# A change to a kernel

A Trainium2 kernel in Tile. Each change is traced through the code before it is run; then its result is given, and at the end why.

## The inputs

From the reference program:

~~~python
D_MODEL = 1024
BATCH = 1
SEQ = 256
DEPTH = 2
D_MIX = D_MODEL
D_ATTN = D_MIX // 2
D_POOL = D_MIX - D_ATTN
N_HEADS = 8
HEAD_DIM = D_ATTN // N_HEADS
ROT_DIM = HEAD_DIM // 4
ROPE_THETA = 500000.0
MOBA_BLOCK = 256
MOBA_TOPK = 3
Q_CHUNK = 32
POOL_WINDOWS = (2, 4, 8, 16)
N_POOL_GROUPS = len(POOL_WINDOWS)
POOL_GROUP = D_POOL // N_POOL_GROUPS
D_IN = 3 * D_ATTN + D_POOL
N_EXPERTS = 16
N_EXPERT_GROUPS = 4
EXPERTS_PER_GROUP = N_EXPERTS // N_EXPERT_GROUPS
TOP_K = 2
D_EXPERT = 512
DEEPNORM_ALPHA = (2 * DEPTH) ** 0.25
DEEPNORM_BETA = (8 * DEPTH) ** -0.25
N_MOD = 6
LN_EPS = 1e-5
NEG_INF = -1e30
kernel_name = "hymba_moba_pool_grouped_moe_deepnorm"
_drawn_inputs = setup_inputs
def setup_inputs(seed: int = 0) -> dict:
    key = jax.random.key(seed)
    ks = jax.random.split(key, 20)
    f32 = jnp.float32
    nrm = lambda k, shape, s: jax.random.normal(k, shape, f32) * s
    x = jax.random.normal(ks[0], (BATCH, SEQ, D_MODEL), f32)
    c = jax.random.normal(ks[1], (BATCH, D_MODEL), f32)
    w_mod = nrm(ks[2], (DEPTH, D_MODEL, N_MOD * D_MODEL), 0.5 * D_MODEL ** -0.5)
    b_mod = nrm(ks[3], (DEPTH, N_MOD * D_MODEL), 0.02)
    w_in = nrm(ks[4], (DEPTH, D_MODEL, D_IN), D_MODEL ** -0.5)
    col_scale = jnp.concatenate([jnp.ones((2 * D_ATTN,), f32),
                                 jnp.full((D_ATTN,), DEEPNORM_BETA, f32),
                                 jnp.ones((D_POOL,), f32)])
    w_in = w_in * col_scale
    w_pool = nrm(ks[5], (DEPTH, N_POOL_GROUPS, POOL_GROUP, POOL_GROUP), POOL_GROUP ** -0.5 * DEEPNORM_BETA)
    pool_scale = 1.0 + nrm(ks[6], (DEPTH, D_POOL), 0.1)
    w_out = nrm(ks[7], (DEPTH, D_MIX, D_MODEL), D_MIX ** -0.5 * DEEPNORM_BETA)
    ln1_g = 1.0 + nrm(ks[8], (DEPTH, D_MODEL), 0.05)
    ln1_b = nrm(ks[9], (DEPTH, D_MODEL), 0.02)
    w_router = nrm(ks[10], (D_MODEL, N_EXPERTS), D_MODEL ** -0.5)
    router_bias = nrm(ks[11], (N_EXPERTS,), 0.01)
    w_gate = nrm(ks[12], (DEPTH, N_EXPERTS, D_MODEL, D_EXPERT), D_MODEL ** -0.5)
    w_up = nrm(ks[13], (DEPTH, N_EXPERTS, D_MODEL, D_EXPERT), D_MODEL ** -0.5)
    w_down = nrm(ks[14], (DEPTH, N_EXPERTS, D_EXPERT, D_MODEL), D_EXPERT ** -0.5 * DEEPNORM_BETA)
    ln2_g = 1.0 + nrm(ks[15], (DEPTH, D_MODEL), 0.05)
    ln2_b = nrm(ks[16], (DEPTH, D_MODEL), 0.02)
    return {"x": x, "c": c, "w_mod": w_mod, "b_mod": b_mod, "w_in": w_in,
            "w_pool": w_pool, "pool_scale": pool_scale, "w_out": w_out,
            "ln1_g": ln1_g, "ln1_b": ln1_b, "w_router": w_router,
            "router_bias": router_bias, "w_gate": w_gate, "w_up": w_up,
            "w_down": w_down, "ln2_g": ln2_g, "ln2_b": ln2_b}
def setup_inputs(seed=0):
    import zlib
    import numpy as np
    out = dict(_drawn_inputs(seed))
    spreads = {}
    factors = {'b_mod': 3.182, 'pool_scale': 6.646}
    for name, (base, spread) in spreads.items():
        noise = np.random.default_rng([zlib.crc32(name.encode()), seed]).standard_normal(out[name].shape)
        drawn = base * np.exp(spread * noise) if base else spread * noise
        out[name] = __import__('jax').numpy.asarray(drawn.astype(out[name].dtype))
    for name, factor in factors.items():
        out[name] = (out[name] * factor).astype(out[name].dtype)
    return out
~~~

## The kernel

This version passes the check below.

~~~python
import math
from contextlib import ExitStack
import concourse.bass as bass
import concourse.tile as tile
from concourse import mybir
from concourse._compat import with_exitstack
F = mybir.dt.float32
BF = mybir.dt.bfloat16
FR = mybir.dt.float32r
I32 = mybir.dt.int32
AF = mybir.ActivationFunctionType
OP = mybir.AluOpType
AX = mybir.AxisListType
D = 1024
S = 256
DEPTH = 2
NH = 8
DH = 64
NE = 16
DE = 512
CAP = 64
NPAIR = NE // 2
WINDOWS = (2, 4, 8, 16)
ALPHA = (2 * DEPTH) ** 0.25
EPS = 1e-5
NEG = -1e30
NS = 20
SCRATCH = 2048
OFF = 1000.0
class Stream:
    def __init__(self, nc, pool, limit):
        self.nc, self.pool, self.limit = nc, pool, limit
        self.items, self.tiles = [], {}
        self.issued = 0
        self.live = 0
    def add(self, key, src):
        self.items.append((key, src))
    def pump(self):
        while self.issued < len(self.items) and self.live < self.limit:
            key, src = self.items[self.issued]
            self.issued += 1
            if callable(src):
                src()
                continue
            t = self.pool.tile([128, 2048], F, name="wr")
            v = t[:, 0:src.shape[1] * src.shape[2]].rearrange("p (a b) -> p a b", a=src.shape[1])
            self.nc.sync.dma_start(v, src)
            self.tiles[key] = v
            self.live += 1
    def allow(self, limit):
        self.limit = limit
        self.pump()
    def get(self, key):
        return self.tiles[key]
    def free(self, key):
        del self.tiles[key]
        self.live -= 1
        self.pump()
@with_exitstack
def tile_trunk(ctx, tc, x, c, w_mod, b_mod, w_in, w_pool, pool_scale, w_out, ln1_g, ln1_b,
               w_router, router_bias, w_gate, w_up, w_down, ln2_g, ln2_b, rope_t, out):
    nc = tc.nc
    V, A, P, T = nc.vector, nc.scalar, nc.gpsimd, nc.tensor
    const = ctx.enter_context(tc.tile_pool(name="const", bufs=1))
    ring = ctx.enter_context(tc.tile_pool(name="ring", bufs=NS))
    big = ctx.enter_context(tc.tile_pool(name="big", bufs=1))
    s2p = ctx.enter_context(tc.tile_pool(name="s2p", bufs=7))
    prt = ctx.enter_context(tc.tile_pool(name="prt", bufs=1))
    s1p = ctx.enter_context(tc.tile_pool(name="s1p", bufs=3))
    tiny = ctx.enter_context(tc.tile_pool(name="tiny", bufs=2))
    psp = ctx.enter_context(tc.tile_pool(name="psp", bufs=8, space=bass.MemoryType.PSUM))
    ctx.enter_context(tc.manual_schedule())
    def ps():
        return psp.tile([128, 512], F, name="ps")
    def slot(dt=F):
        return ring.tile([128, 2048], dt, name="wr")
    def s2(n=512):
        return s2p.tile([128, 512], F, name="s2")[:, :n]
    st = Stream(nc, ring, 4)
    def add_mod(l, v):
        for q in range(4):
            st.add(("m", l, v, q), w_mod[l].rearrange("(p k) n -> p k n", k=8)
                   [:, 2 * q:2 * q + 2, v * D:(v + 1) * D])
    def add_in(l):
        w = w_in[l].rearrange("(k p) n -> p k n", p=128)
        for q in range(4):
            st.add(("in", l, "qk", q), w[:, 2 * q:2 * q + 2, 0:D])
        for i, nm in ((3, "p"), (2, "v")):
            for q in range(2):
                st.add(("in", l, nm, q), w[:, 4 * q:4 * q + 4, i * 512:(i + 1) * 512])
    def add_out(l):
        for q in (2, 3, 0, 1):
            st.add(("out", l, q), w_out[l].rearrange("(k p) n -> p k n", p=128)[:, 2 * q:2 * q + 2, :])
    def pieces(nm, i):
        last = i == NPAIR - 1
        if nm == "d":
            return [(0, 4, 0), (0, 2, 1), (2, 4, 1)] if last else [(0, 4, 0), (0, 4, 1)]
        return [(0, 4, 0), (4, 6, 0), (6, 8, 0)] if last and nm == "u" else [(0, 4, 0), (4, 8, 0)]
    def add_pair(l, i):
        for nm, w in (("g", w_gate), ("u", w_up), ("d", w_down)):
            for q, (k0, k1, n) in enumerate(pieces(nm, i)):
                for e in (2 * i, 2 * i + 1):
                    st.add((nm, l, e, q), w[l, e].rearrange("(p k) n -> p k n", p=128)[:, k0:k1, n * 512:(n + 1) * 512])
    xt = big.tile([128, 2, D], F, name="xt")
    wps = {}
    def load_wp(l):
        wps[l] = const.tile([128, 4, 128], F, name="wp", bufs=1)
        nc.sync.dma_start(wps[l], w_pool[l].rearrange("g c e -> c g e"))
    add_mod(0, 1)
    st.add("x", lambda: nc.sync.dma_start(xt, x[0].rearrange("(t p) d -> p t d", p=128)))
    add_mod(0, 0)
    for l in range(DEPTH):
        add_in(l)
        st.add(("wp", l), lambda l=l: load_wp(l))
        for v in (2, 4, 3):
            add_mod(l, v)
        add_out(l)
        add_mod(l, 5)
        if l + 1 < DEPTH:
            add_mod(l + 1, 1)
        for i in range(NPAIR):
            add_pair(l, i)
        if l + 1 < DEPTH:
            add_mod(l + 1, 0)
    cc = const.tile([128, 8], F, name="cc")
    nc.sync.dma_start(cc, c.rearrange("a (p k) -> (a p) k", k=8))
    st.pump()
    condT = const.tile([128, 8, 32], F, name="condT")
    P.memset(condT, 0.0)
    th = tiny.tile([128, 8], F, name="th")
    A.activation(th, cc, AF.Tanh, scale=0.5)
    V.tensor_scalar(th, th, 0.5, 0.5, op0=OP.mult, op1=OP.add)
    V.tensor_mul(condT[:, :, 0], th, cc)
    NV = DEPTH * 6
    first = slot()
    brow, zt = first[:, 0:D], first[:, D:D + 512]
    A.dma_start(brow[0:NV], b_mod.rearrange("l (v d) -> (l v) d", d=D))
    norms = (ln1_g, ln1_b, ln2_g, ln2_b)
    P.memset(zt[0:32], 0.0)
    for j, a in enumerate(norms):
        A.dma_start(zt[4 * j:4 * j + 4], a.rearrange("l (n d) -> (l n) d", n=2))
    for j, v in enumerate((2, 5)):
        A.dma_start(zt[16 + 4 * j:20 + 4 * j], b_mod[:, v * D:(v + 1) * D].rearrange("l (n d) -> l n d", n=2))
    psrow = const.tile([8, 128], F, name="psrow")
    A.dma_start(psrow, pool_scale.rearrange("l (g p) -> (l g) p", p=128))
    cs = const.tile([128, 2, 16], F, name="cs")
    A.dma_start(cs, rope_t)
    wr = const.tile([128, 8, 32], F, name="wr_")
    P.memset(wr, 0.0)
    A.dma_start(wr[:, :, 0:NE], w_router.rearrange("(p k) e -> p k e", k=8))
    rb = const.tile([128, NE], F, name="rb")
    A.dma_start(rb, bass.AP(tensor=router_bias.tensor, offset=router_bias.offset, ap=[[0, 128], [1, NE]]))
    st.allow(NS - 1)
    jp = const.tile([128, 128], I32, name="jp")
    P.iota(jp, pattern=[[1, 128]], base=0, channel_multiplier=-1)
    ident = const.tile([128, 128], F, name="ident")
    V.tensor_scalar(ident, jp, 0.0, None, op0=OP.is_equal)
    mhalf = const.tile([128, 1], F, name="mhalf")
    V.memset(mhalf, -0.5)
    mask = const.tile([128, 128], F, name="mask")
    V.tensor_scalar(mask, jp, 0.0, NEG, op0=OP.is_gt, op1=OP.mult)
    tri = const.tile([128, 128], BF, name="tri")
    V.tensor_scalar(tri, jp, 0.0, None, op0=OP.is_gt)
    ones = const.tile([128, 128], BF, name="ones")
    V.memset(ones, 1.0)
    onesf = const.tile([128, 1], F, name="onesf")
    V.memset(onesf, 1.0)
    slots = const.tile([128, 128], F, name="slots")
    P.iota(slots, pattern=[[1, 128]], base=-int(OFF), channel_multiplier=0, allow_small_or_imprecise_dtypes=True)
    selm = const.tile([128, 2], F, name="selm")
    V.tensor_add(selm, ident[:, 0:64:32], ident[:, 64:128:32])
    sel16 = const.tile([128, 32], F, name="sel16")
    V.reduce_sum(sel16, ident.rearrange("p (j e) -> p e j", e=32), axis=AX.X)
    before = const.tile([128, 4, 4], F, name="before")
    V.memset(before, 0.0)
    for i in range(1, 4):
        V.memset(before[:, i, 0:i], 1.0)
    firstw = const.tile([128, 4], F, name="firstw")
    for g in range(4):
        V.memset(firstw[:, g:g + 1], 4.0 - g)
    rcnt = const.tile([128, 4, 16], F, name="rcnt")
    P.iota(rcnt, pattern=[[0, 4], [1, 16]], base=1, channel_multiplier=0, allow_small_or_imprecise_dtypes=True)
    for g, w in enumerate(WINDOWS):
        V.tensor_scalar(rcnt[:, g], rcnt[:, g], float(w), None, op0=OP.min)
    V.reciprocal(rcnt, rcnt)
    pscol = const.tile([128, 8], F, name="pscol")
    bcol = const.tile([128, 2, 8, 16], F, name="bcol")
    rowz = const.tile([128, 512], BF, name="rowz")
    selz = const.tile([128, 32], BF, name="selz")
    def bias_cols():
        t_ = ps()
        T.transpose(t_[:, 0:8], psrow, ident[0:8, 0:8])
        A.copy(pscol, t_[:, 0:8])
        b = ps()
        bv = b[:, 0:256].rearrange("p (m k r) -> p m k r", m=2, k=8)
        for k in range(8):
            T.transpose(bv[:, 0, k, 0:NV], brow[0:NV, k * 128:(k + 1) * 128], ident[0:NV, 0:NV])
            T.transpose(bv[:, 1, k, 0:NV], brow[0:NV, k::8], ident[0:NV, 0:NV])
        A.copy(bcol[:, :, :, 0:NV], bv[:, :, :, 0:NV])
    def row_parts():
        z = ps()
        id3 = s2(96)
        V.tensor_copy(id3[0:32].rearrange("p (g r) -> p g r", g=3), ident[0:32, None, 0:32].to_broadcast([32, 3, 32]))
        T.matmul(z[0:96], id3[0:32], zt[0:32], start=True, stop=True)
        zr, zb = s2(), s2p.tile([128, 512], BF, name="s2")
        P.memset(rowz, 0.0)
        V.tensor_copy(zb[0:96], z[0:96])
        V.tensor_copy(rowz[0:32], zb[0:32])
        V.tensor_sub(zr[0:96], z[0:96], zb[0:96])
        V.tensor_copy(zb[0:96], zr[0:96])
        V.tensor_copy(rowz[32:64], zb[32:64])
        V.tensor_sub(zr[0:96], zr[0:96], zb[0:96])
        V.tensor_copy(rowz[64:96], zr[64:96])
        V.tensor_add(selz, ident[:, 0:32], ident[:, 32:64])
        V.tensor_add(selz, selz, ident[:, 64:96])
    colt = {}
    gb = {}
    macc = {}
    def mod_mm(l, v):
        acc = ps()
        for q in range(4):
            w = st.get(("m", l, v, q))
            for kk in range(2):
                for n in range(2):
                    j = 2 * kk + n
                    T.matmul(acc[32 * j:32 * j + 32, :], condT[:, 2 * q + kk, :], w[:, kk, n * 512:(n + 1) * 512],
                             start=(q == 0), stop=(q == 3))
            st.free(("m", l, v, q))
        macc[l, v] = acc
    def mod_fin(l, v):
        acc = macc.pop((l, v))
        part = prt.tile([128, 512], F, name="part")
        A.copy(part, acc)
        if v == 5:
            return lambda: spread(l, v, [(selm[:, n:n + 1], part) for n in range(2)])
        b = ps()
        for k in range(4):
            T.transpose(b[:, k * 128:(k + 1) * 128], part[:, k * 128:(k + 1) * 128], ident)
        col = const.tile([128, 8], F, name=f"col{v}", bufs=2)
        V.reduce_sum(col.rearrange("p (n k) -> p n k", n=2),
                     b.rearrange("p (k o n r) -> p n k o r", k=4, o=2, n=2)[:, :, :, :, 0], axis=AX.X)
        V.scalar_tensor_tensor(col, col, 1.0 if v == 1 else 0.0, bcol[:, 0, :, 6 * l + v], op0=OP.add, op1=OP.add)
        colt[l, v] = col
    def spread(l, v, parts):
        t = big.tile([128, D], F, name="gb")
        for n, (sel, src) in enumerate(parts):
            b = ps()
            r = 16 + 4 * (2, 5).index(v) + 2 * l + n
            T.matmul(b, sel.to_broadcast([128, 128]), src, start=True, stop=False)
            T.matmul(b, selz[:, r:r + 1].to_broadcast([128, 128]), rowz, start=False, stop=True)
            A.copy(t[:, n * 512:(n + 1) * 512], b)
        gb[l, v] = t
    def mod_dve(l, v, acc):
        for q in range(4):
            w = st.get(("m", l, v, q))
            for kk in range(2):
                k = 2 * q + kk
                if k == 0:
                    V.tensor_scalar(acc, w[:, kk], condT[:, k, 0:1], None, op0=OP.mult)
                else:
                    V.scalar_tensor_tensor(acc, w[:, kk], condT[:, k, 0:1], acc, op0=OP.mult, op1=OP.add)
            st.free(("m", l, v, q))
    def mod_dve_fin(l, v, acc):
        if v == 2:
            spread(l, v, [(onesf, acc[:, n * 512:(n + 1) * 512]) for n in range(2)])
            return
        col = const.tile([128, 8], F, name=f"col{v}", bufs=2)
        for h in range(2):
            b = ps()
            for k in range(4):
                T.transpose(b[:, k * 128:(k + 1) * 128], acc[:, 4 * h + k::8], ident)
            V.reduce_sum(col[:, 4 * h:4 * h + 4], b.rearrange("p (k r) -> p k r", k=4), axis=AX.X)
        V.scalar_tensor_tensor(col, col, 1.0 if v == 4 else 0.0, bcol[:, 1, :, 6 * l + v], op0=OP.add, op1=OP.add)
        colt[l, v] = col
    def stats(src):
        b = tiny.tile([128, 2, 6], F, name="bn")
        for h in range(2):
            V.bn_stats(b[:, h, :], src[:, h * 512:(h + 1) * 512])
        return stats_end(b)
    def stats_end(b):
        mv = tiny.tile([128, 2], F, name="mv")
        V.bn_aggr(mv, b)
        rs = tiny.tile([128, 1], F, name="rs")
        V.tensor_scalar_add(rs, mv[:, 1:2], EPS)
        P.tensor_tensor(rs, rs, mhalf, op=OP.pow)
        return mv, rs
    def plain(dst, src):
        mv, rs = stats(src)
        V.tensor_scalar(dst, src, mv[:, 0:1], rs, op0=OP.subtract, op1=OP.mult)
    def affine(dst, src, tmp, G, B, st_=None):
        mv, rs = st_ or stats(src)
        V.scalar_tensor_tensor(tmp, src, mv[:, 0:1], G, op0=OP.subtract, op1=OP.mult)
        V.scalar_tensor_tensor(dst, tmp, rs, B, op0=OP.mult, op1=OP.add)
    def norm_rows(l, j):
        w = slot()
        ts = [w[:, 0:D], w[:, D:2 * D]]
        for i, t in enumerate(ts):
            for n in range(2):
                r = 4 * (j + i) + 2 * l + n
                b = ps()
                T.matmul(b, selz[:, r:r + 1].to_broadcast([128, 128]), rowz, start=True, stop=True)
                A.copy(t[:, n * 512:(n + 1) * 512], b)
        return ts
    def enter(l, t, hT, xn):
        for h in range(2):
            b = ps()
            for k in range(4):
                kk = 4 * h + k
                T.transpose(b[:, k * 128:(k + 1) * 128], xn[:, t, kk * 128:(kk + 1) * 128], ident)
            for k in range(4):
                kk = 4 * h + k
                o, i = hT[:, kk, t * 128:(t + 1) * 128], b[:, k * 128:(k + 1) * 128]
                if h and t:
                    V.tensor_scalar(o, i, colt[l, 1][:, kk:kk + 1], colt[l, 0][:, kk:kk + 1], op0=OP.mult, op1=OP.add)
                else:
                    A.activation(o, i, AF.Identity, scale=colt[l, 1][:, kk:kk + 1], bias=colt[l, 0][:, kk:kk + 1])
    def mixer(l, hT, xn, ready):
        pq = [[ps(), ps()] for _ in range(2)]
        def qk_mm(t):
            for q in range(4):
                w = st.get(("in", l, "qk", q))
                for kk in range(2):
                    for n in range(2):
                        k = 2 * q + kk
                        T.matmul(pq[t][n], hT[:, k, t * 128:(t + 1) * 128], w[:, kk, n * 512:(n + 1) * 512],
                                 start=(k == 0), stop=(k == 7))
                if t:
                    st.free(("in", l, "qk", q))
        ready(0)
        qk_mm(0)
        ready(1)
        st.allow(NS - 6)
        qk = big.tile([128, 2, D], F, name="xn")
        for t in range(2):
            if t:
                qk_mm(1)
            A.activation(qk[:, t, 0:512], pq[t][0], AF.Copy, scale=DH ** -0.5)
            A.copy(qk[:, t, 512:1024], pq[t][1])
        acc2 = slot()
        acc = {2: acc2[:, 0:D], 4: acc2[:, D:2 * D]}
        mod_dve(l, 2, acc[2])
        if l:
            mod_dve(l, 4, acc[4])
        rope(qk)
        if not l:
            mod_dve(l, 4, acc[4])
        def fin_shift():
            mod_dve_fin(l, 2, acc[2])
            mod_dve_fin(l, 4, acc[4])
            acc[3] = slot()[:, 0:D]
        pp = [ps(), ps()]
        for q in range(2):
            w = st.get(("in", l, "p", q))
            for kk in range(4):
                k = 4 * q + kk
                for g in range(4):
                    T.matmul(pp[g // 2][:, (g % 2) * 256:(g % 2) * 256 + 256], w[:, kk, g * 128:(g + 1) * 128], hT[:, k, :],
                             start=(k == 0 and g % 2 == 0), stop=(k == 7), skip_group_check=True)
            st.free(("in", l, "p", q))
        zw = slot()
        pz = zw[:, 0:1088].rearrange("p (g s) -> p g s", g=4)
        SB = zw[:, 1088:1904].rearrange("p (g s) -> p g s", g=3)
        SA = slot()[:, 0:1088].rearrange("p (g s) -> p g s", g=4)
        P.memset(pz[:, :, 0:16], 0.0)
        for t in range(2):
            A.copy(pz[:, 2 * t:2 * t + 2, 16:272], pp[t].rearrange("p (g s) -> p g s", g=2))
        pr = pool(pz, SA, SB)
        if l:
            fin_shift()
        w = slot()
        qT = w[:, 0:D].rearrange("p (c s) -> p c s", c=4)
        kT = w[:, D:2 * D].rearrange("p (c s) -> p c s", c=4)
        T0 = w[:, 0:D].rearrange("p (h s) -> p h s", h=8)
        for t in range(2):
            for n, dst in ((0, qT), (1, kT)):
                b = ps()
                for cq in range(4):
                    T.transpose(b[:, cq * 128:(cq + 1) * 128], qk[:, t, n * 512 + cq * 128:n * 512 + (cq + 1) * 128], ident)
                (A.copy if n else V.tensor_copy)(dst[:, :, t * 128:(t + 1) * 128], b.rearrange("p (c s) -> p c s", c=4))
        b0 = [ps(), ps()]
        for cq in range(4):
            for o in range(2):
                T.matmul(b0[o][:, cq * 128:(cq + 1) * 128], qT[64 * o:64 * o + 64, cq, 0:128],
                         kT[64 * o:64 * o + 64, cq, 0:128], start=True, stop=True)
        b1 = [[ps(), ps()] for _ in range(2)]
        for cq in range(4):
            for o in range(2):
                T.matmul(b1[cq // 2][o][:, (cq % 2) * 256:(cq % 2) * 256 + 256], qT[64 * o:64 * o + 64, cq, 128:256],
                         kT[64 * o:64 * o + 64, cq, :], start=True, stop=True)
        w = slot()
        vt = w[:, 0:D].rearrange("p (t d) -> p t d", t=2)
        P0 = w[:, D:2 * D].rearrange("p (c o s) -> p c o s", c=4, o=2)
        w = slot()
        P1 = [w[:, hf * D:(hf + 1) * D].rearrange("p (c o s) -> p c o s", c=2, o=2) for hf in range(2)]
        nm = tiny.tile([128, 3, 8], F, name="nm", bufs=1)
        sm = tiny.tile([128, 3, 8], F, name="sm", bufs=1)
        def softmax(i, Pt, bk, n, nh):
            for o in range(2):
                v = bk[o].rearrange("p (c s) -> p c s", c=nh)
                V.tensor_add(v[:, :, n - 128:n], v[:, :, n - 128:n], mask[:, None, :].to_broadcast([128, nh, 128]))
                V.tensor_reduce(nm[:, i, o:2 * nh:2], v, axis=AX.X, op=OP.max, negate=True)
                for c_ in range(nh):
                    j = 2 * c_ + o
                    A.activation(Pt[:, c_, o], v[:, c_], AF.Exp, bias=nm[:, i, j:j + 1], accum_out=sm[:, i, j:j + 1])
        def normal(i, Pt, n, nh):
            V.reciprocal(sm[:, i, 0:2 * nh], sm[:, i, 0:2 * nh])
            V.tensor_mul(Pt, Pt, sm[:, i, 0:2 * nh].rearrange("p (c o) -> p c o", o=2)[:, :, :, None]
                         .to_broadcast([128, nh, 2, n]))
        softmax(0, P0, b0, 128, 4)
        softmax(1, P1[0], b1[0], 256, 2)
        normal(0, P0, 128, 4)
        softmax(2, P1[1], b1[1], 256, 2)
        pv = [ps(), ps()]
        P0h = P0.rearrange("p c o s -> p (c o) s")
        for q in range(2):
            w = st.get(("in", l, "v", q))
            for kk in range(4):
                k = 4 * q + kk
                for t in range(2):
                    T.matmul(pv[t], hT[:, k, t * 128:(t + 1) * 128], w[:, kk, :], start=(k == 0), stop=(k == 7))
            st.free(("in", l, "v", q))
            if q == 0:
                for j in range(2):
                    b = ps()
                    for hh in range(4):
                        T.transpose(b[:, hh * 128:(hh + 1) * 128], P0h[:, 4 * j + hh], ident)
                    A.copy(T0[:, 4 * j:4 * j + 4], b.rearrange("p (h s) -> p h s", h=4))
        for t in range(2):
            A.copy(vt[:, t], pv[t])
        normal(1, P1[0], 256, 2)
        normal(2, P1[1], 256, 2)
        catT = big.tile([128, 8, S], F, name="hT")
        pool_out(l, pr, catT)
        if not l:
            fin_shift()
        mod_dve(l, 3, acc[3])
        b = ps()
        for cq in range(4):
            for o in range(2):
                h = 2 * cq + o
                T.matmul(b[64 * o:64 * o + 64, cq * 128:(cq + 1) * 128], vt[:, 0, h * 64:(h + 1) * 64], T0[:, h],
                         start=True, stop=True, skip_group_check=True)
        A.copy(catT[:, 0:4, 0:128], b.rearrange("p (c s) -> p c s", c=4))
        G, B = norm_rows(l, 0)
        w = slot()
        xn2 = [w[:, t * D:(t + 1) * D] for t in range(2)]
        xnT = slot().rearrange("p (k s) -> p k s", k=8)
        st.allow(NS - 6)
        py = [[ps(), ps()] for _ in range(2)]
        def out_mm(t):
            for n in range(2):
                for q in (2, 3, 0, 1):
                    w = st.get(("out", l, q))
                    for kk in range(2):
                        k = 2 * q + kk
                        T.matmul(py[t][n], catT[:, k, t * 128:(t + 1) * 128], w[:, kk, n * 512:(n + 1) * 512],
                                 start=(q == 2 and kk == 0), stop=(q == 1 and kk == 1))
                    if t == 1 and n == 1:
                        st.free(("out", l, q))
        sc2, g1 = colt[l, 4], gb[l, 2]
        wrp = const.tile([128, 8, 32], F, name="wrp", bufs=1)
        P.tensor_mul(wrp, wr, sc2[:, :, None].to_broadcast([128, 8, 32]))
        def norms_of(t):
            z = xn2[t]
            bn = tiny.tile([128, 2, 6], F, name="bn")
            for n in range(2):
                c0 = slice(n * 512, (n + 1) * 512)
                V.tensor_mul(z[:, c0], py[t][n], g1[:, c0])
                V.scalar_tensor_tensor(z[:, c0], xt[:, t, c0], ALPHA, z[:, c0], op0=OP.mult, op1=OP.add)
                V.bn_stats(bn[:, n, :], z[:, c0])
            affine(xt[:, t], z, z, G, B, stats_end(bn))
            plain(z, xt[:, t])
        def turn(t):
            for h in range(2):
                b = ps()
                for k in range(4):
                    T.transpose(b[:, k * 128:(k + 1) * 128], xn2[t][:, 4 * h + k::8], ident)
                A.copy(xnT[:, 4 * h:4 * h + 4, t * 128:(t + 1) * 128], b.rearrange("p (k s) -> p k s", k=4))
        out_mm(0)
        norms_of(0)
        for hf in range(2):
            T1 = [s2().rearrange("p (h s) -> p h s", h=4) for _ in range(2)]
            Ph = P1[hf].rearrange("p c o s -> p (c o) s")
            for j in range(2):
                b = ps()
                for hh in range(4):
                    T.transpose(b[:, hh * 128:(hh + 1) * 128], Ph[:, hh, j * 128:(j + 1) * 128], ident)
                A.copy(T1[j], b.rearrange("p (h s) -> p h s", h=4))
            b = ps()
            for c2 in range(2):
                for j in range(2):
                    for o in range(2):
                        hh = 2 * c2 + o
                        h = 4 * hf + hh
                        T.matmul(b[64 * o:64 * o + 64, c2 * 128:(c2 + 1) * 128], vt[:, j, h * 64:(h + 1) * 64], T1[j][:, hh],
                                 start=(j == 0), stop=(j == 1), skip_group_check=True)
            A.copy(catT[:, 2 * hf:2 * hf + 2, 128:256], b[:, 0:256].rearrange("p (c s) -> p c s", c=2))
        mod_dve_fin(l, 3, acc[3])
        st.allow(NS - 3)
        sh2 = colt[l, 3]
        out_mm(1)
        bb = ps()
        for k in range(8):
            j = k % 4
            T.matmul(bb[32 * j:32 * j + 32, 0:1], wr[:, k, :], sh2[:, k:k + 1], start=(k < 4), stop=(k >= 4))
        rbias = const.tile([128, 1], F, name="rbias", bufs=1)
        A.copy(rbias, bb[:, 0:1])
        rpart = s2(S)
        def logits(t):
            bl = ps()
            for k in range(8):
                j = k % 4
                T.matmul(bl[32 * j:32 * j + 32, 0:128], wrp[:, k, :], xnT[:, k, t * 128:(t + 1) * 128],
                         start=(k < 4), stop=(k >= 4))
            A.activation(rpart[:, t * 128:(t + 1) * 128], bl[:, 0:128], AF.Identity, bias=rbias)
        xh = big.tile([128, 2, D], FR, name="hT")
        xl = big.tile([128, 2, D], FR, name="xn")
        def split(t):
            P.tensor_sub(xl[:, t], xn2[t], xh[:, t].bitcast(F))
        turn(0)
        A.copy(xh[:, 0], xn2[0])
        logits(0)
        mod_mm(l, 5)
        gate = mod_fin(l, 5)
        if l + 1 < DEPTH:
            mod_mm(l + 1, 1)
        norms_of(1)
        split(0)
        turn(1)
        logits(1)
        pl = ps()
        lg = [pl[:, t * 16:t * 16 + 16] for t in range(2)]
        for t in range(2):
            T.matmul(lg[t], rpart[:, t * 128:(t + 1) * 128], sel16[:, 0:NE], start=True, stop=True)
        return xh, xl, xn2, lg, split, gate
    def rope(qk):
        for t in range(2):
            r = qk[:, t].rearrange("p (h d) -> p h d", d=DH)
            x1, x2 = r[:, :, 0:8], r[:, :, 8:16]
            co = cs[:, t:t + 1, 0:8].to_broadcast([128, 16, 8])
            si = cs[:, t:t + 1, 8:16].to_broadcast([128, 16, 8])
            tm = s2().rearrange("p (a h d) -> p a h d", a=4, d=8)
            V.tensor_mul(tm[:, 0], x1, co)
            V.tensor_mul(tm[:, 1], x2, si)
            V.tensor_mul(tm[:, 2], x2, co)
            V.tensor_mul(tm[:, 3], x1, si)
            V.tensor_sub(x1, tm[:, 0], tm[:, 1])
            V.tensor_add(x2, tm[:, 2], tm[:, 3])
    def pool(pz, SA, SB):
        P.tensor_add(SA[:, :, 1:272], pz[:, :, 1:272], pz[:, :, 0:271])
        P.tensor_add(SB[:, :, 3:272], SA[:, 1:4, 3:272], SA[:, 1:4, 1:270])
        P.tensor_add(SA[:, 2:4, 7:272], SB[:, 1:3, 7:272], SB[:, 1:3, 3:268])
        P.tensor_add(SB[:, 2, 16:272], SA[:, 3, 16:272], SA[:, 3, 8:264])
        res = []
        for g, w in enumerate(WINDOWS):
            s_ = SB[:, g - 1] if g % 2 else SA[:, g]
            P.tensor_mul(s_[:, 16:32], s_[:, 16:32], rcnt[:, g])
            P.tensor_scalar(s_[:, 32:272], s_[:, 32:272], 1.0 / w, 0.0, op0=OP.mult, op1=OP.add)
            P.tensor_sub(s_[:, 16:272], s_[:, 16:272], pz[:, g, 16:272])
            res.append(s_[:, 16:272])
        return res
    def pool_out(l, res, catT):
        wp = wps[l]
        for g2 in range(2):
            b = ps()
            for i in range(2):
                g = 2 * g2 + i
                T.matmul(b[:, i * 256:(i + 1) * 256], wp[:, g, :], res[g], start=True, stop=True)
            for i in range(2):
                g = 2 * g2 + i
                A.activation(catT[:, 4 + g, :], b[:, i * 256:(i + 1) * 256], AF.Identity,
                             scale=pscol[:, 4 * l + g:4 * l + g + 1])
    def router(l, lg, xh, xn2, split, gate):
        def tn(shape, name, dt=F):
            return tiny.tile([128] + shape, dt, name=name, bufs=1)
        mx = tn([2], "r_mx")
        sm = tn([2], "r_sm")
        ex = tn([2, 16], "r_ex")
        for t in range(2):
            V.tensor_reduce(mx[:, t:t + 1], lg[t], axis=AX.X, op=OP.max, negate=True)
            A.activation(ex[:, t], lg[t], AF.Exp, bias=mx[:, t:t + 1], accum_out=sm[:, t:t + 1])
        A.copy(xh[:, 1], xn2[1])
        split(1)
        gate()
        V.reciprocal(sm, sm)
        se = tn([8, 4], "r_se")
        sv = se.rearrange("p (t g) e -> p t (g e)", t=2)
        V.tensor_mul(sv, ex, sm[:, :, None].to_broadcast([128, 2, 16]))
        V.tensor_add(sv, sv, rb[:, None, :].to_broadcast([128, 2, 16]))
        gt = tn([8, 4, 4], "r_gt")
        eq = tn([8, 4, 4], "r_eq")
        si = se[:, :, :, None].to_broadcast([128, 8, 4, 4])
        sj = se[:, :, None, :].to_broadcast([128, 8, 4, 4])
        V.tensor_tensor(gt, sj, si, op=OP.is_gt)
        V.tensor_tensor(eq, sj, si, op=OP.is_equal)
        V.tensor_mul(eq, eq, before[:, None, :, :].to_broadcast([128, 8, 4, 4]))
        V.tensor_add(gt, gt, eq)
        rk = tn([8, 4], "r_rk")
        V.reduce_sum(rk, gt, axis=AX.X)
        tp = tn([8, 4], "r_tp")
        V.scalar_tensor_tensor(tp, rk, 1.5, se, op0=OP.is_lt, op1=OP.mult)
        gs = tn([2, 4], "r_gs")
        V.reduce_sum(gs.rearrange("p t g -> p (t g)"), tp, axis=AX.X)
        gm = tn([2], "r_gm")
        V.reduce_max(gm, gs, axis=AX.X)
        fg = tn([2, 4], "r_fg")
        V.tensor_tensor(fg, gs, gm[:, :, None].to_broadcast([128, 2, 4]), op=OP.is_equal)
        V.tensor_mul(fg, fg, firstw[:, None, :].to_broadcast([128, 2, 4]))
        V.reduce_max(gm, fg, axis=AX.X)
        V.tensor_tensor(fg, fg, gm[:, :, None].to_broadcast([128, 2, 4]), op=OP.is_equal)
        M = tn([2, 16], "r_M", BF)
        V.scalar_tensor_tensor(M.rearrange("p t (g e) -> p (t g) e", g=4), rk, 1.5,
                               fg.rearrange("p t g -> p (t g)")[:, :, None].to_broadcast([128, 8, 4]),
                               op0=OP.is_lt, op1=OP.mult)
        pb = ps()
        pos = pb[:, 0:32].rearrange("p (t e) -> p t e", t=2)
        T.matmul(pos[:, 0], tri, M[:, 0], start=True, stop=True)
        T.matmul(pos[:, 1], ones, M[:, 0], start=True, stop=False)
        T.matmul(pos[:, 1], tri, M[:, 1], start=False, stop=True)
        pc = ps()
        T.matmul(pc[:, 0:16], ones, M[:, 0], start=True, stop=False)
        T.matmul(pc[:, 0:16], ones, M[:, 1], start=False, stop=True)
        posm = tn([2, 16], "r_posm")
        V.scalar_tensor_tensor(posm, M, -OFF, pos, op0=OP.mult, op1=OP.add)
        def rest():
            gates = tn([2, 16], "r_gates")
            V.tensor_mul(gates, ex, M)
            V.reduce_sum(mx, gates, axis=AX.X)
            V.reciprocal(mx, mx)
            V.tensor_scalar(mx, mx, 0.5, None, op0=OP.mult)
            V.tensor_mul(gates, gates, mx[:, :, None].to_broadcast([128, 2, 16]))
            cnt = tiny.tile([128, 17], I32, name="r_cnt", bufs=1)
            V.tensor_copy(cnt[:, 0:16], pc[:, 0:16])
            V.reduce_max(cnt[:, 16:17], pc[:, 0:16], axis=AX.X)
            return gates, cnt
        return posm, rest
    def experts(l, xh, xl, posm, rest):
        sc2, sh2 = colt[l, 4], colt[l, 3]
        XE, GC, STt, GU, ACT, AT, O = {}, {}, {}, {}, {}, {}, {}
        SX, SG = {}, {}
        def onehot(i):
            e0 = 2 * i
            Sx = s2p.tile([128, 2, 4, 64], FR, name="s2")
            for t in range(2):
                V.tensor_tensor(Sx[:, t], slots[:, None, 0:64].to_broadcast([128, 4, 64]),
                                posm[:, t, e0:e0 + 4, None].to_broadcast([128, 4, 64]), op=OP.is_equal)
            SX[i] = Sx
        def gated(i):
            Sg = s2().rearrange("p (t e s) -> p t e s", t=2, e=4)
            V.tensor_mul(Sg, SX[i].bitcast(F), gates[:, :, 2 * i:2 * i + 4, None].to_broadcast([128, 2, 4, 64]))
            SG[i] = Sg
        def gather(i):
            Sx = SX[i]
            xe = slot().rearrange("p (k s) -> p k s", k=8)
            for h in range(4):
                b = ps()
                for k in range(2):
                    n = 0
                    for t in range(2):
                        for xs in (xh, xl):
                            T.matmul(b[:, k * 256:(k + 1) * 256], xs[:, t, 2 * h + k::8],
                                     Sx[:, t].rearrange("p e s -> p (e s)"), start=(n == 0), stop=(n == 3))
                            n += 1
                for k in range(2):
                    kk = 2 * h + k
                    o = xe[:, kk]
                    if h % 2:
                        V.tensor_scalar(o, b[:, k * 256:(k + 1) * 256], sc2[:, kk:kk + 1], sh2[:, kk:kk + 1],
                                        op0=OP.mult, op1=OP.add)
                    else:
                        A.activation(o, b[:, k * 256:(k + 1) * 256], AF.Identity, scale=sc2[:, kk:kk + 1],
                                     bias=sh2[:, kk:kk + 1])
            XE[i] = XE[i + 1] = xe
        def scatter(i):
            for j in range(2):
                b = ps()
                for t in range(2):
                    T.transpose(b[:, t * 128:(t + 1) * 128], SG[i][:, t, 2 * j:2 * j + 2].rearrange("p e s -> p (e s)"), ident)
                so = s1p.tile([128, S], FR, name="sT", bufs=3)
                V.tensor_scalar(so, b[:, 0:S], 0.0, None, op0=OP.is_gt)
                gc = tiny.tile([128, 1], F, name="gc", bufs=3)
                V.reduce_sum(gc, b[:, 0:S], axis=AX.X)
                STt[i + j], GC[i + j] = so, gc
        def gate_up(i):
            bs = {}
            for nm in ("g", "u"):
                bs[nm] = ps()
                for q, (k0, k1, _) in enumerate(pieces(nm, i)):
                    for k in range(k0, k1):
                        for j in range(2):
                            c0 = 128 * (i % 2) + 64 * j
                            T.matmul(bs[nm][64 * j:64 * j + 64, :], XE[i][:, k, c0:c0 + 64],
                                     st.get((nm, l, 2 * i + j, q))[:, k - k0, :], start=(k == 0), stop=(k == 7))
                    for j in range(2):
                        st.free((nm, l, 2 * i + j, q))
            GU[i] = bs
        def silu(i):
            bs = GU.pop(i)
            th = s2()
            A.activation(th, bs["g"], AF.Tanh, scale=0.5)
            V.scalar_tensor_tensor(th, th, 1.0, bs["g"], op0=OP.add, op1=OP.mult)
            a = s2()
            V.tensor_mul(a, th, bs["u"])
            ACT[i] = a
        def act_t(i):
            b = ps()
            for k in range(4):
                T.transpose(b[:, k * 128:(k + 1) * 128], ACT[i][:, k::4], ident)
            a = s2().rearrange("p (k s) -> p k s", k=4)
            A.copy(a, b.rearrange("p (k s) -> p k s", k=4))
            AT[i] = a
        def down(i):
            last = i == NPAIR - 1
            w = slot(FR)
            O[i] = oh, ol = w[:, 0:D], w[:, D:2 * D]
            bo = [ps(), ps()]
            for q, (k0, k1, n) in enumerate(pieces("d", i)):
                for k in range(k0, k1):
                    for j in range(2):
                        T.matmul(bo[n][64 * j:64 * j + 64, :], AT[i][:, k, 64 * j:64 * j + 64],
                                 st.get(("d", l, 2 * i + j, q))[:, k - k0, :], start=(k == 0), stop=(k == 3))
                for j in range(2):
                    st.free(("d", l, 2 * i + j, q))
                if k1 < 4:
                    continue
                o = s2()
                c0 = slice(n * 512, (n + 1) * 512)
                V.scalar_tensor_tensor(o, bo[n], GC[i], g2[:, c0], op0=OP.mult, op1=OP.mult)
                if last and n:
                    break
                A.copy(oh[:, c0], o)
                V.tensor_sub(ol[:, c0], o, oh[:, c0].bitcast(F))
            if last:
                for t in range(2):
                    combine_mm(i, t, 0, XB[t][0], False)
                    V.bn_stats(bn[t][:, 0, :], XB[t][0])
                for t in range(2):
                    T.matmul(XB[t][1], STt[i][:, t * 128:(t + 1) * 128].bitcast(F), o, start=False, stop=True)
                    V.bn_stats(bn[t][:, 1, :], XB[t][1])
        def combine_mm(i, t, n, b, start=True):
            for j, o in enumerate(O[i]):
                T.matmul(b, STt[i][:, t * 128:(t + 1) * 128], o[:, n * 512:(n + 1) * 512], start=(start and j == 0), stop=(j == 1))
        def combine(i, ts=(0, 1)):
            for t in ts:
                for n in range(2):
                    c0 = slice(n * 512, (n + 1) * 512)
                    b = ps()
                    combine_mm(i, t, n, b)
                    V.tensor_add(xt[:, t, c0], xt[:, t, c0], b)
        bn = [tiny.tile([128, 2, 6], F, name="bnx") for _ in range(2)]
        def over(e, base, n, w0, w1, xo):
            pe = tiny.tile([128, 2], F, name="o_pe", bufs=1)
            V.tensor_scalar(pe, posm[:, :, e], -float(base), None, op0=OP.add)
            Sx = s2p.tile([128, 2, 128], FR, name="s2")
            V.tensor_tensor(Sx[:, :, 0:n], slots[:, None, 0:n].to_broadcast([128, 2, n]),
                            pe[:, :, None].to_broadcast([128, 2, n]), op=OP.is_equal)
            Sg = s2(256).rearrange("p (t s) -> p t s", t=2)
            V.tensor_mul(Sg[:, :, 0:n], Sx[:, :, 0:n].bitcast(F), gates[:, :, e, None].to_broadcast([128, 2, n]))
            xe = xo.rearrange("p (k s) -> p k s", k=8)
            for h in range(2):
                b = ps()
                for k in range(4):
                    m = 0
                    for t in range(2):
                        for xs in (xh, xl):
                            T.matmul(b[:, k * 128:k * 128 + n], xs[:, t, 4 * h + k::8], Sx[:, t, 0:n],
                                     start=(m == 0), stop=(m == 3))
                            m += 1
                for k in range(4):
                    kk = 4 * h + k
                    V.tensor_scalar(xe[:, kk, 0:n], b[:, k * 128:k * 128 + n], sc2[:, kk:kk + 1], sh2[:, kk:kk + 1],
                                    op0=OP.mult, op1=OP.add)
            b = ps()
            for t in range(2):
                T.transpose(b[0:n, t * 128:(t + 1) * 128], Sg[:, t, 0:n], ident)
            sg = s2(S)
            V.tensor_copy(sg[0:n], b[0:n, 0:S])
            bs = []
            for w in (w_gate, w_up):
                acc = ps()
                for q in range(4):
                    t_ = (w0, w1)[q % 2].rearrange("p (k n) -> p k n", k=2)
                    P.dma_start(t_, w[l, e].rearrange("(p k) n -> p k n", p=128)[:, 2 * q:2 * q + 2, :])
                    for kk in range(2):
                        k = 2 * q + kk
                        T.matmul(acc[0:n, :], xe[:, k, 0:n], t_[:, kk, :], start=(k == 0), stop=(k == 7))
                bs.append(acc)
            th = s2()
            A.activation(th[0:n], bs[0][0:n], AF.Tanh, scale=0.5)
            V.scalar_tensor_tensor(th[0:n], th[0:n], 1.0, bs[0][0:n], op0=OP.add, op1=OP.mult)
            a = s2()
            V.tensor_mul(a[0:n], th[0:n], bs[1][0:n])
            b = ps()
            for k in range(4):
                T.transpose(b[:, k * 128:k * 128 + n], a[0:n, k::4], ident[0:n, 0:n])
            aT = s2().rearrange("p (k s) -> p k s", k=4)
            V.tensor_copy(aT[:, :, 0:n], b.rearrange("p (k s) -> p k s", k=4)[:, :, 0:n])
            bo = [ps(), ps()]
            for k in range(4):
                t_ = (w0, w1)[k % 2]
                P.dma_start(t_, w_down[l, e].rearrange("(p k) n -> p k n", p=128)[:, k, :])
                for m in range(2):
                    T.matmul(bo[m][0:n, :], aT[:, k, 0:n], t_[:, m * 512:(m + 1) * 512], start=(k == 0), stop=(k == 3))
            o = xo
            for m in range(2):
                V.tensor_mul(o[0:n, m * 512:(m + 1) * 512], bo[m][0:n], g2[0:n, m * 512:(m + 1) * 512])
            for t in range(2):
                for m in range(2):
                    b = ps()
                    T.matmul(b, sg[0:n, t * 128:(t + 1) * 128], o[0:n, m * 512:(m + 1) * 512], start=True, stop=True)
                    V.tensor_add(xt[:, t, m * 512:(m + 1) * 512], xt[:, t, m * 512:(m + 1) * 512], b)
        def past():
            w_ = slot()
            ws = w_[:, 0:D], w_[:, D:2 * D], slot()[:, 0:D]
            most = nc.values_load(cnt[0:1, 16:17], min_val=0, max_val=S)
            with tc.If(most > CAP):
                for e in range(NE):
                    ce = nc.values_load(cnt[0:1, e:e + 1], min_val=0, max_val=S)
                    with tc.If(ce > CAP):
                        over(e, CAP, 128, *ws)
                        with tc.If(ce > CAP + 128):
                            over(e, CAP + 128, S - CAP - 128, *ws)
        g2 = gb[l, 5]
        st.allow(NS - 1)
        onehot(0)
        gather(0)
        gates, cnt = rest()
        for t in range(2):
            A.activation(xt[:, t], xt[:, t], AF.Copy, scale=ALPHA)
        for i in range(NPAIR):
            if i == NPAIR - 2:
                st.allow(NS - 5)
            if i == NPAIR - 1:
                combine(i - 1)
                past()
                nrm = norm_rows(l, 2)
                XB = [[ps() for _ in range(2)] for _ in range(2)]
                for t in range(2):
                    for n in range(2):
                        T.matmul(XB[t][n], ident, xt[:, t, n * 512:(n + 1) * 512], start=True, stop=False)
            more = i % 2 and i + 1 < NPAIR
            if more:
                onehot(i + 1)
                gated(i + 1)
            gate_up(i)
            if i == 0:
                st.allow(NS - 2)
                gated(0)
                scatter(0)
                if l + 1 < DEPTH:
                    mod_fin(l + 1, 1)
            silu(i)
            if 0 < i < NPAIR - 1:
                combine(i - 1, (0, 1) if more else (0,))
            act_t(i)
            if more:
                gather(i + 1)
                scatter(i + 1)
            elif 0 < i < NPAIR - 1:
                combine(i - 1, (1,))
            down(i)
        def norm(t, n, dst, mv, rs):
            c0 = slice(n * 512, (n + 1) * 512)
            V.scalar_tensor_tensor(dst, XB[t][n], mv[:, 0:1], nrm[0][:, c0], op0=OP.subtract, op1=OP.mult)
            V.scalar_tensor_tensor(dst, dst, rs, nrm[1][:, c0], op0=OP.mult, op1=OP.add)
        return [stats_end(b) for b in bn], norm
    mod_mm(0, 1)
    bias_cols()
    mod_fin(0, 1)
    for l in range(DEPTH):
        hT = big.tile([128, 8, S], F, name="hT")
        xn = big.tile([128, 2, D], F, name="xn")
        if l == 0:
            mod_mm(0, 0)
            for t in range(2):
                mv, rs = stats(xt[:, t])
                V.tensor_scalar(xn[:, t], xt[:, t], mv[:, 0:1], rs, op0=OP.subtract, op1=OP.mult)
            mod_fin(0, 0)
            def ready(t):
                enter(0, t, hT, xn)
                if t:
                    row_parts()
        else:
            mod_mm(l, 0)
            def ready(t):
                b = tiny.tile([128, 2, 6], F, name="bn")
                for n in range(2):
                    c0 = slice(n * 512, (n + 1) * 512)
                    norm(t, n, xt[:, t, c0], *ends[t])
                    V.bn_stats(b[:, n, :], xt[:, t, c0])
                mv, rs = stats_end(b)
                V.tensor_scalar(xn[:, t], xt[:, t], mv[:, 0:1], rs, op0=OP.subtract, op1=OP.mult)
                if not t:
                    mod_fin(l, 0)
                enter(l, t, hT, xn)
        xh, xl, xn2, lg, split, gate = mixer(l, hT, xn, ready)
        r = router(l, lg, xh, xn2, split, gate)
        ends, norm = experts(l, xh, xl, *r)
    for t in range(2):
        for n in range(2):
            c0 = slice(n * 512, (n + 1) * 512)
            norm(t, n, xt[:, t, c0], *ends[t])
            if t:
                nc.sync.dma_start(out[0, 128:256, c0], xt[:, t, c0])
        if not t:
            nc.sync.dma_start(out[0, 0:128, :], xt[:, t])
_INS = ["x", "c", "w_mod", "b_mod", "w_in", "w_pool", "pool_scale", "w_out", "ln1_g", "ln1_b", "w_router",
        "router_bias", "w_gate", "w_up", "w_down", "ln2_g", "ln2_b"]
def _rope_table():
    import numpy as np
    inv = np.float32(500000.0) ** (-(np.arange(8, dtype=np.float32) * np.float32(2.0) / np.float32(16)))
    ang = np.arange(S, dtype=np.float32)[:, None] * inv[None, :].astype(np.float32)
    t = np.concatenate([np.cos(ang), np.sin(ang)], axis=1).astype(np.float32)
    return np.ascontiguousarray(t.reshape(2, 128, 16).transpose(1, 0, 2))
def kernel(**inputs):
    import numpy as _np
    import concourse.bacc as _bacc
    import concourse.tile as _tile
    from concourse import mybir as _mybir
    from concourse.bass_utils import run_bass_kernel_spmd as _run
    nc = _bacc.Bacc("TRN2", target_bir_lowering=False, num_devices=1, dynamic_dma_scratch_size=SCRATCH)
    arrays, args = {}, []
    inputs = dict(inputs)
    inputs["rope"] = _rope_table()
    for name in _INS + ["rope"]:
        a = _np.ascontiguousarray(inputs[name])
        arrays[f"in_{name}_dram"] = a
        args.append(nc.dram_tensor(f"in_{name}_dram", a.shape, _mybir.dt.from_np(a.dtype), kind="ExternalInput").ap())
    args.append(nc.dram_tensor("out_0_dram", (1, S, D), _mybir.dt.float32, kind="ExternalOutput").ap())
    with _tile.TileContext(nc) as tc:
        tile_trunk(tc, *args)
    r = _run(nc, [arrays], core_ids=[0])
    return r.results[0]["out_0_dram"]
~~~

## The check

Each version is built for the chip and then run in the instruction-level simulator with its race detector on. The run must end, and the outputs must be finite and agree with the reference within bounds. A version can fail by a data race, a semaphore race, a deadlock, NaN or inf, wrong values, a read of memory that it has not written, or a refusal by the build. The simulator fills memory that was never written with NaN and refuses most reads of bytes that still belong to an earlier tile. Tile gives a tile its slot at its first write; tiles of one tag take their slots in the order in which the code first writes them, while other ready work may be reordered; a deadlock over slots is found when the kernel is built.

## Change 1, to the kernel above

~~~diff
--- before.py
+++ after.py
@@ -693,6 +693,10 @@
                                      st.get((nm, l, 2 * i + j, q))[:, k - k0, :], start=(k == 0), stop=(k == 7))
                     for j in range(2):
                         st.free((nm, l, 2 * i + j, q))
+                if i == NPAIR - 1 and nm == "g":
+                    for t in range(2):
+                        for n in range(2):
+                            combine_mm(i - 1, t, n, XB[t][n], False, False)
             GU[i] = bs
         def silu(i):
             bs = GU.pop(i)
@@ -737,9 +741,10 @@
                 for t in range(2):
                     T.matmul(XB[t][1], STt[i][:, t * 128:(t + 1) * 128].bitcast(F), o, start=False, stop=True)
                     V.bn_stats(bn[t][:, 1, :], XB[t][1])
-        def combine_mm(i, t, n, b, start=True):
+        def combine_mm(i, t, n, b, start=True, stop=True):
             for j, o in enumerate(O[i]):
-                T.matmul(b, STt[i][:, t * 128:(t + 1) * 128], o[:, n * 512:(n + 1) * 512], start=(start and j == 0), stop=(j == 1))
+                T.matmul(b, STt[i][:, t * 128:(t + 1) * 128], o[:, n * 512:(n + 1) * 512],
+                         start=(start and j == 0), stop=(stop and j == 1))
         def combine(i, ts=(0, 1)):
             for t in ts:
                 for n in range(2):
@@ -828,20 +833,15 @@
         for t in range(2):
             A.activation(xt[:, t], xt[:, t], AF.Copy, scale=ALPHA)
         for i in range(NPAIR):
-            if i == NPAIR - 2:
+            if i == NPAIR - 3:
                 st.allow(NS - 5)
-            if i == NPAIR - 1:
-                combine(i - 1)
-                past()
-                nrm = norm_rows(l, 2)
-                XB = [[ps() for _ in range(2)] for _ in range(2)]
-                for t in range(2):
-                    for n in range(2):
-                        T.matmul(XB[t][n], ident, xt[:, t, n * 512:(n + 1) * 512], start=True, stop=False)
             more = i % 2 and i + 1 < NPAIR
             if more:
                 onehot(i + 1)
                 gated(i + 1)
+            if i == NPAIR - 2:
+                past()
+                nrm = norm_rows(l, 2)
             gate_up(i)
             if i == 0:
                 st.allow(NS - 2)
@@ -858,6 +858,11 @@
                 scatter(i + 1)
             elif 0 < i < NPAIR - 1:
                 combine(i - 1, (1,))
+            if i == NPAIR - 2:
+                XB = [[ps() for _ in range(2)] for _ in range(2)]
+                for t in range(2):
+                    for n in range(2):
+                        T.matmul(XB[t][n], ident, xt[:, t, n * 512:(n + 1) * 512], start=True, stop=False)
             down(i)
         def norm(t, n, dst, mv, rs):
             c0 = slice(n * 512, (n + 1) * 512)
~~~

### Trace

1. The diff, hunk by hunk.
- Hunk 1, `gate_up`: for i = 7, after the "g" matmuls, four calls `combine_mm(6, t, n, XB[t][n], False, False)`, eight matmuls into the XB banks. They read `STt[6]` (tag "sT") and `O[6]` (tag "wr").
- Hunk 2, `combine_mm`: new argument `stop`, default True.
- Hunk 3, pair loop: `st.allow(NS - 5)` moves from i = 6 to i = 5. The i = 7 block goes, with `combine(6)`. `past()` and `norm_rows(l, 2)` move to i = 6, before `gate_up(6)`. Tags "wr", "ps", "s2".
- Hunk 4: four XB tiles of tag "ps" and their identity matmuls from `xt` move to i = 6, between `combine(5, (1,))` and `down(6)`.

2. Does `xt` hold everything when XB is seeded? At i = 6, `more = i % 2 and ...` is 0. So `combine(5, (0,))` runs after `silu(6)` and `combine(5, (1,))` after `act_t(6)`; both come before the seeding. Pairs 0 to 5 are in `xt`. `past()` adds its part to `xt` earlier in the same trip. Pair 6 enters XB in `gate_up(7)`, pair 7 in `down(7)`. Each term is added once; no write to `xt` follows the seeding inside `experts`.

3. Are the names defined for `past()` at i = 6? It reads `cnt`, `gates`, `posm`, `xh`, `xl`, `g2`, all written before the loop. `xt` was scaled by ALPHA before the loop. Closed by `gates, cnt = rest()`.

4. Accumulation flags on XB. Each XB tile is `[128, 512]` fp32, one whole bank. The identity matmul has `start=True, stop=False`. The new matmuls have `start=(False and j == 0)` and `stop=(False and j == 1)`, both False. In `down(7)`, `combine_mm(i, t, 0, XB[t][0], False)` stops at j = 1, and the `XB[t][1]` matmul has `stop=True`. The Trainium skill, page "PSUM — Partial Sum Buffer", states that a first matmul clears written-bits only in its own bank, so starts in other banks leave XB accumulating.

5. Operands of the new matmuls. `STt[6]` is written in `scatter(6)` at i = 5, `O[6]` by `A.copy(oh...)` and `V.tensor_sub(ol...)` in `down(6)`, both halves since `last` is false. Both are FR in SBUF, output fp32 in PSUM, 128 by 512. Tag "sT" has 3 slots: `STt[5]` is last read in `combine(5, (1,))`, `STt[6]` and `STt[7]` are the final two allocations of the layer. No shortage.

6. PSUM slots, tag "ps", `bufs=8`. XB holds 4 from the end of i = 6 until `norm`. Before the seeding, `GU[6]` is freed by `silu(6)` and the `act_t` and `combine` tiles by their readers. Then in code order:
- `down(6)`: `bo[0]`, `bo[1]`, total 6; each freed by its `V.scalar_tensor_tensor(o, bo[n], ...)`.
- `gate_up(7)`: g, u, at most 8 with both `bo` still live.
- `act_t(7)`: waits at worst for `bo` of pair 6 or for `silu(7)`, both earlier in code.
- `down(7)`: two more, after `silu(7)` released g and u.
Every wait is for a release that earlier code provides. The new matmuls wait on `ol` from Vector, which depends only on `down(6)`.

7. Ring slots, tag "wr", NS = 20. The stream may hold `limit` tiles, and lowering the limit by `allow` only stops new loads; `live` falls only through `free`. Each pair frees 12 tiles: 4 g, 4 u, 4 d; pair 7 frees 4, 6, 6. The limit is NS − 2 = 18 from i = 0. At the top of i = 5, `live` is 18 and the limit becomes 15. `gate_up(5)` frees 8, so `live` settles at 15 while items remain.

8. Non-stream ring tiles at i = 5. `XE[4]` (shared with pair 5) and `O[4]` are live at the start: 18 + 2 = 20. `O[4]` is last read in `combine(4, (0, 1))`, `XE[4]` in `gate_up(5)`. `gather(6)` allocates `XE[6]`, `down(5)` allocates `O[5]`. End of i = 5: stream 15, `XE[6]`, `O[5]`, total 17.

9. Is the stream really at 15 then? In layer 0 pairs 6 and 7 leave 12 + 16 = 28 items, followed by layer 1's. In layer 1 the same 28 remain. Either way 15 are issued: all 12 of pair 6 and three g tiles of pair 7.

10. `past()` at i = 6: `w_ = slot()` and `slot()[:, 0:D]`, two tiles, written inside the `tc.If` blocks by `P.dma_start(t_, ...)` and `V.tensor_scalar(xe...)`. Total 17 + 2 = 19. They fit, and are released after the block.

11. `norm_rows(l, 2)`: one `slot()`, held until `norm`. Even with the two `past` tiles still counted the total is 20. After the block it is 15 + `XE[6]` + `O[5]` + `nrm` = 18.

12. The rest of i = 6. `gate_up(6)` frees and reloads, stream at most 15. `O[5]` is released after `combine(5, (1,))`. `down(6)` allocates `O[6]`: 15 + `XE[6]` + `nrm` + `O[6]` = 18. At i = 7: `O[6]` is read in `gate_up(7)`, `XE[6]` freed there, `down(7)` adds `O[7]`. At most 19 even with everything counted. Later code sees the same limit, 15, as before.

13. Order within the tag. Each reload follows the `free` of a tile whose readers are earlier in code, and no count passes 20, so no first write waits on a later instruction. The conditional block is scheduled as one unit; its two ring tiles have slots without any release from after it.

14. Tag "s2", `bufs=7`, across `past()`. At the end of i = 5, `SX[6]` was last read by `gather(6)`, `SG[6]` by `scatter(6)`, `ACT[5]` by `act_t(5)`, `AT[5]` and `o` in `down(5)`. None is live at `past()`. `over` allocates `Sx`, `Sg`, `sg`, `th`, `a`, `aT`: 6 of 7.

15. PSUM across `past()`. No "ps" tile is open at the top of i = 6: `bo` of pair 5 is read in `down(5)`, XB is not yet written. The `V.reduce_max` into `cnt` released `pc` in `rest()`. `over` has all 8 banks.

16. Removed block. `combine(6)` took with it four Vector adds into `xt` and their waits on the matmuls. The identity matmuls now depend on the adds of `combine(5, ...)`, a read after write on `xt` that Tile tracks. `bn_stats` reads XB after its final matmul on the same tile.

17. `XB` and `nrm` are assigned in `experts` at i = 6 and read by closures at i = 7 and in `norm`, so both names are bound in time. `norm_rows` reads `selz` and `rowz`, written in `row_parts()` in layer 0.

18. Weighing. The sum is unchanged up to the order of fp32 additions, and no slot count exceeds its pool. The riskiest new access is the pair of `past()` ring tiles and `nrm` taken while `XE[6]` and `O[5]` are live, reaching 20 of 20; `st.allow(NS - 5)` at `i == NPAIR - 3` closes it. The next risk is XB held over `down(6)`, peaking at 8 of 8 banks with releases from earlier code. The forecast is a pass, with a slot deadlock at build as the remaining possibility.

Verdict before the run: it passes the check (chance of passing: 82 in 100).

### Result

The version passed the check.

## Why change 1 passed

A near version deadlocked:

~~~text
DeadlockException: Deadlock detected!
Tile s2_2071 (needed by I-2053, BassTileConditionalBlock from kernel.py::821) is waiting for a slot of tag 's2' (without tag= or offset=, a tile's tag is its name) of pool 's2p' (bufs=7); only 1 of that tag's slots is held (by s2_2027), but this control-flow block can't start until as many are free as its body uses.
If the tiles on a line above must be live at the same time, raise bufs= for their tag or give some of them another tag.
  line 934, in kernel: with _tile.TileContext(nc) as tc:
~~~

From that version to this one:

~~~diff
--- before.py
+++ after.py
@@ -840,4 +840,7 @@
                 onehot(i + 1)
                 gated(i + 1)
+            if i == NPAIR - 2:
+                past()
+                nrm = norm_rows(l, 2)
             gate_up(i)
             if i == 0:
@@ -857,6 +860,4 @@
                 combine(i - 1, (1,))
             if i == NPAIR - 2:
-                past()
-                nrm = norm_rows(l, 2)
                 XB = [[ps() for _ in range(2)] for _ in range(2)]
                 for t in range(2):
~~~

The change moves `past()` one trip earlier, and its position inside trip i = 6 was the place most likely to break. By the message's rule, a control-flow block cannot start until as many slots of a tag are free as its body uses. The near version's block waited on tag 's2' (`bufs=7`) with a single slot held, by s2_2027, so the body of `past()` needs all seven free, although one `over` call allocates only six (`Sx`, `Sg`, `sg`, `th`, `a`, `aT`).

In the near version `past()` stood after `act_t(6)` and `combine(i - 1, (1,))`, before `down(6)`. There `AT[6]`, the `s2()` tile written by `A.copy(a, ...)` in `act_t`, is still live: its readers are the matmuls of `down(6)`, after the block. It is likely s2_2027; the message does not say which line made that tile.

This version has `if i == NPAIR - 2: past()` before `gate_up(i)`. At that point `SX[6]` and `SG[6]` were last read in `gather(6)` and `scatter(6)`, `AT[5]` and `o` in `down(5)`, so every "s2" tile is released by earlier code. The original kernel had the same protection, with `past()` at the top of trip 7. Behaviour on the chip: not run.

The trace in hindsight. Step 14 decided it: "None is live at `past()`" is the condition that the near version broke. Its "6 of 7" is false as the block's need: one `over` call allocates 6, but the message shows the block stuck with one of seven held, so it needs all 7 and no slot is spare. Step 7's "`live` settles at 15 while items remain" holds, in layer 1 too: of the 28 tiles of pairs 6 and 7, 15 are issued at the end of i = 5, pair 6's 12 frees issue 12 more, and `live` falls below 15 only after pair 7's first free has issued the last one. The result settles step 18's doubts: ring slots at `past()` and 8 PSUM banks with XB held over `down(6)`.

To carry over. When a `tc.If` block is moved in a Tile kernel, list for each pool tag in which its body first writes tiles the tiles written before the block, not used in it and read after it; the block starts only when as many of the tag's slots are free as its body takes for them, and that need can be the whole pool.
